# A change to a kernel

A Trainium2 kernel in raw Bass. Each change is traced through the code before it is run; then its result is given, and at the end why.

## The inputs

From the reference program:

~~~python
D_MODEL = 1024
BATCH = 1
SEQ = 256
DEPTH = 1
SSD_INNER = D_MODEL
SSD_HEAD_DIM = 64
SSD_HEADS = SSD_INNER // SSD_HEAD_DIM
SSD_GROUPS = 4
SSD_STATE = 128
SSD_CHUNK = 128
SSD_CONV = 4
SSD_BC = SSD_GROUPS * SSD_STATE
SSD_CONV_CH = SSD_INNER + 2 * SSD_BC
DT_MIN = 0.001
DT_MAX = 0.1
ATT_HEAD_DIM = 64
ATT_HEADS = D_MODEL // 128
ATT_INNER = ATT_HEADS * ATT_HEAD_DIM
Q_BLOCK = 128
N_GROUPS = 4
EXPERTS_PER_GROUP = 4
N_EXPERTS = N_GROUPS * EXPERTS_PER_GROUP
TOP_K = 2
EXPERT_FF = D_MODEL // 2
IN_SIZES = (SSD_INNER, SSD_CONV_CH, SSD_HEADS, ATT_INNER, ATT_INNER, ATT_INNER, ATT_HEADS, D_MODEL, D_MODEL)
N_IN = sum(IN_SIZES)
N_MOD = 6
DEEPNORM_ALPHA = (2 * DEPTH) ** 0.25
DEEPNORM_BETA = (8 * DEPTH) ** -0.25
LN_EPS = 1e-5
DEPTH_2 = 2
HEAD_DIM = 64
ROPE_THETA = 10000.0
NORM_EPS = 1e-6
QUERY_BLOCK = 128
N_MEM = 256
SWA_HEADS = 8
SWA_KV_HEADS = 2
SWA_WINDOW = 128
NSA_HEADS = 8
NSA_KV_GROUPS = 2
NSA_CMP_BLOCK = 32
NSA_CMP_STRIDE = 16
NSA_SEL_BLOCK = 64
def setup_inputs(seed=0):
    out = dict(first_inputs(seed))
    for name, value in second_inputs(seed + 1).items():
        if name != "x":
            out[name + "_2"] = value
    return out
def setup_inputs(seed=0):
    import zlib
    import numpy as np
    out = dict(_drawn_inputs(seed))
    spreads = {}
    factors = {'b_mod': 3.553,
     'conv_b': 5.441,
     'd_skip': 3.688,
     'ssd_norm_w': 4.55,
     'b_router_group': 6.046,
     'b_router_expert': 8.0,
     'swa_sinks_2': 3.651,
     'nsa_pe_k_2': 8.0,
     'mla_q_norm_2': 3.851,
     'norm_xattn_2': 3.464}
    for name, (base, spread) in spreads.items():
        noise = np.random.default_rng([zlib.crc32(name.encode()), seed]).standard_normal(out[name].shape)
        drawn = base * np.exp(spread * noise) if base else spread * noise
        out[name] = jnp.asarray(drawn.astype(out[name].dtype))
    for name, factor in factors.items():
        out[name] = (out[name] * factor).astype(out[name].dtype)
    return out
~~~

## The kernel

This version passes the check below. Parts that the changes do not touch are left out, as marked.

~~~python
from contextlib import ExitStack
import numpy as np
import concourse.bass as bass
from concourse import mybir
F32 = mybir.dt.float32
F32R = mybir.dt.float32r
I32 = mybir.dt.int32
ALU = mybir.AluOpType
ACT = mybir.ActivationFunctionType
AX_X = mybir.AxisListType.X
P = 128
SEQ = 256
TB = SEQ // P
D = 1024
KD = D // P
HALF = 512
# ... lines 17 to 19 left out
SSD_HEADS, SSD_P, SSD_GROUPS, SSD_N = 16, 64, 4, 128
SSD_R = SSD_HEADS // SSD_GROUPS
CONV_TILES = (D + 2 * SSD_GROUPS * SSD_N) // P
CONV_K = 4
FOX_HEADS = 8
# ... lines 25 to 35 left out
LAYERS = 2
HEADS, HD = 8, 64
# ... lines 38 to 40 left out
MLA_Q, MLA_KV, MLA_QK, MLA_ROPE = 384, 256, 96, 32
XH, XD = 4, 128
# ... lines 43 to 48 left out
IN_ORDERS = ([1, 0, 2, 3, 4, 5], [0, 1, 2, 4, 3, 5])
PAIRED = (0, 2)
SLOTS = 3
SLOT = KD * HALF
# ... lines 53 to 55 left out
    def __init__(self, ap, full, free, given=0):
        self.ap, self.full, self.free, self.given = ap, full, free, given
        self.start, self.per, self.uses, self.total = {}, {}, {}, given
    def begin(self, part, per_round):
        self.part, self.start[part], self.per[part], self.uses[part] = part, self.total, per_round, {}
# ... lines 61 to 69 left out
    def nth(self, part, name, rnd=0):
        return self.start[part] + rnd * self.per[part] + self.uses[part][rnd if part == "layer" else 0].index(name) + 1
class Steps:
    def __init__(self, eng, sem):
        self.eng, self.sem, self.base, self.n, self.rnd, self.per = eng, sem, 0, 0, 0, 0
    def begin(self, rnd, per):
        self.n, self.rnd, self.per = 0, rnd, per
    def done(self, ins):
        ins.then_inc(self.sem, 1)
        self.n += 1
    def settle(self):
        self.eng.wait_ge(self.sem, self.base + self.rnd * self.per + self.n)
# ... lines 82 to 85 left out
class Named:
    def __init__(self, sem, **parts):
        self.sem, self.parts, self.start, total = sem, {}, {}, 0
        for part, (rounds, names) in parts.items():
            self.parts[part], self.start[part] = names, total
            total += rounds * len(names[0] if isinstance(names, tuple) else names)
        self.total = total
    def at(self, part, name, rnd=0):
        names = self.parts[part]
        if isinstance(names, tuple):
# ... lines 96 to 104 stand in the diff
LAYER_CHUNKS = ([f"in{i}" for i in IN_ORDERS[0]] + ["g0", "qb", "kvb", "g1", "g2", "cmp", "g3", "g4", "g5"]
                + ["bra", "brb", "brc", "memk", "out0", "out1", "memv", "xq", "xo"]
                + [f"gu{i}" for i in range(KFF // 2)] + [f"fd{i}" for i in range(6)])
FOX_STEPS = [("fox", pp, qb) for pp in range(2) for qb in range(TB)]
# ... lines 109 to 116 left out
FILLERS = {("fox", 0, 0): ("gs0", 0), ("fox", 0, 1): ("gs0", 1)}
# ... lines 118 to 121 left out
    done = sum(GATE_PARTS_AT[:n])
# ... lines 123 to 125 left out
FIRST_SPLIT = [f"xbc{i}" for i in range(4)] + ["q", "k", "v", "z0", "z1", "ga0", "ga1"]
SPLIT = ["bra", "brb", "brc", "memk", "out0", "out1", "memv", "xq", "xo"] + [f"gu{i}" for i in range(KFF // 2)] + [f"fd{i}" for i in range(6)]
SPLITS = ([f"in{i}" for i in IN_ORDERS[0]] + ["g0a", "g0"] + SPLIT[:-1] + ["next in0", "fd5"], [f"in{i}" for i in IN_ORDERS[1][1:]] + ["g0a", "g0"] + SPLIT)
# ... lines 129 to 149 left out
def place_chunks():
    place, at, landed = {}, 0, [0] * SLOTS
    for part, (rounds, names) in PARTS.items():
# ... lines 153 to 160 left out
        landed = [a + rounds * b for a, b in zip(landed, per)]
        at += rounds * len(names)
    return place
PLACE = place_chunks()
# ... lines 165 to 169 left out
def two_blocks(nc, t, out):
    with ExitStack() as ctx, nc.allow_non_contiguous_dma(reason="small vectors turned onto partitions"):
        def sb(name, shape, dt=F32):
            return ctx.enter_context(nc.sbuf_tensor(name, shape, dt))
        def sem(name):
            return ctx.enter_context(nc.semaphore(name))
        ring_at = -(-nc.sbuf_base // 32) * 32
        ring = sb("ring", [P, SLOTS, SLOT])
        x_rows = sb("x_rows", [P, TB, D])
        h_rows_at = -(-nc.sbuf_base // 32) * 32
        h_rows = sb("h_rows", [P, TB, D])
        h_t_at = -(-nc.sbuf_base // 32) * 32
        h_t = sb("h_t", [P, KD, SEQ])
        ident = sb("ident", [P, P])
        tri = sb("tri", [P, SEQ])
# ... lines 185 to 195 left out
        stage = sb("stage", [P, P])
        c_col = sb("c_col", [P, KD])
        c_act = sb("c_act", [P, KD])
        conv_col = sb("conv_col", [P, CONV_TILES * (CONV_K + 1) + KD])
        bias24 = sb("bias24", [P, SSD_HEADS + FOX_HEADS])
        a_log_b = sb("a_log_b", [P, SSD_HEADS])
        d_skip_b = sb("d_skip_b", [P, SSD_HEADS])
        sp = sb("sp", [P, 6, TB, SSD_HEADS + FOX_HEADS])
# ... lines 204 to 233 left out
        strip_head = sb("strip_head", [P, 1])
        arena_at = -(-nc.sbuf_base // 32) * 32
        arena = sb("arena", [P, ARENA])
        ring_r = nc.alloc_sbuf_tensor_at("ring_r", [P, SLOTS, SLOT], F32R, offset=ring_at)
        first_low = nc.alloc_sbuf_tensor_at("first_low", [P, KD, SEQ], F32R, offset=h_rows_at)
# ... lines 239 to 249 left out
        at = 0
        mod = view(at, 6, D)
        xs = view(at, TB, SSD_HEADS, SSD_P)
        at += 6 * D
        b_mod = view(at, 1, 2 * D)
# ... lines 255 to 272 left out
        BIAS_ROW = P - (len(MOD_CHUNKS) - len(MOD_FIRST)) * (HALF // P)
# ... lines 274 to 300 left out
        at = 0
# ... lines 302 to 340 left out
        at = S_AT + 3072
# ... lines 342 to 362 left out
        first_high = view_r("first_high", 6 * D + CONV_TILES * SEQ, KD, SEQ)
# ... lines 364 to 368 left out
        o_low = {"a": view_r("oa_low", LAT_AT - 1024, KF, SEQ), "b": view_r("ob_low", SLOT, KF, SEQ), "c": view_r("oc_low", ROT_AT, KF, SEQ)}
# ... lines 370 to 376 left out
            return Bank(ap, sem(f"{name}_full"), sem(f"{name}_free"))
        G0, G1 = bank("g0", 0, 1), bank("g1", 1, 1)
        S, PT = bank("s", 2, 2), bank("p", 4, 2)
# ... lines 380 to 386 stand in the diff
            if i in MOD_SUMMED and i != 4:
                return (S, PT)[MOD_SUMMED.index(i) % 2]
            if i in (4, 5):
                return G[5 - i]
            if i < len(MOD_FIRST):
                return (S, G0, PT, G1)[i]
            return G[i % 2]
# ... lines 394 to 397 left out
        def mod_cols(i):
            return mod[:, i // 2, i % 2 * HALF:(i % 2 + 1) * HALF]
        def banks_of(part, tag):
            return (S, PT) if part == "layer" and tag in ASIDE else G
# ... lines 402 to 404 left out
        landed = [sem(f"landed{s}") for s in range(SLOTS)]
        in_x, in_small, in_ln, in_stage, in_route = (sem(n) for n in ("in_x", "in_small", "in_ln", "in_stage", "in_route"))
        in_c, in_vec = sem("in_c"), sem("in_vec")
        consts = sem("consts")
# ... lines 409 to 411 left out
        conv_done, conv_tanhed = sem("conv_done"), sem("conv_tanhed")
        angle_ready, sines_ready = sem("angle_ready"), sem("sines_ready")
        sums_exp, forget_ready = sem("sums_exp"), sem("forget_ready")
# ... lines 415 to 424 stand in the diff
        expert_landed = [sem(f"expert_landed_{name}") for name in PAIR_CHUNKS]
        pick_ready, pick_g_ready = sem("pick_ready"), sem("pick_g_ready")
        expert_tanhed = sem("expert_tanhed")
        z_tanhed = sem("z_tanhed")
        norms = ["mix", "qn", "kvn", "mem", "xattn", "ffn"]
        x_ready = Named(sem("x_ready"), mid=(1, ["x0", "x1"]), layer=(LAYERS, ["ffn0", "ffn1"]))
# ... lines 431 to 433 left out
        squares = Named(sem("squares"), first=(1, ["gy0", "gy1"]), layer=(LAYERS, norms), last=(1, ["out0", "out1"]))
        var_ready = Named(sem("var_ready"), first=(1, ["h", "gy0", "gy1", "ln1_0", "h2_0", "ln1_1", "h2_1"]), mid=(1, ["ln2"]), layer=(LAYERS, norms), last=(1, ["out0", "out1"]))
        rstd_ready = Named(sem("rstd_ready"), first=(1, ["h", "gy0", "gy1", "ln1_0", "h2_0", "ln1_1", "h2_1"]), mid=(1, ["ln2"]), layer=(LAYERS, norms), last=(1, ["out0", "out1"]))
        gy_ready = sem("gy_ready")
        rows = Named(sem("rows_ready"), first=(1, ["h_left", "h_right", "gy0", "gy1", "mg0", "mg1", "h2_0", "h2_1"]),
                     layer=(LAYERS, ["swa", "nsa", "twice", "lat", "mk", "blk", "hcv", "mla_v", "ob", "mem", "merged", "xattn"]))
        masked = Named(sem("scores_masked"), first=(1, [step_tag(s) for s in FOX_STEPS]), layer=(LAYERS, [step_tag(s) for s in LAYER_STEPS]))
        probs = Named(sem("probs_ready"), first=(1, [step_tag(s) for s in FOX_STEPS]), layer=(LAYERS, [step_tag(s) for s in LAYER_STEPS]))
# ... lines 442 to 447 left out
        used = {}
        def chunk(eng, part, name, rnd=0):
            slot, count, per = PLACE[part, name]
            eng.wait_ge(landed[slot], count + rnd * per)
            return ring[:, slot, :]
        def high_of(name, rnd):
            return high_w[(name, rnd) if (name, rnd) in high_w else name]
# ... lines 455 to 458 left out
        def keys(w, k, n):
            return w[:, 0:k * n].rearrange("p (k n) -> p k n", n=n)
        block = ctx.enter_context(nc.Block())
        @block.tensor
        def _(pe):
            def claim(b, name, rnd=0):
                v = b.turn(name, rnd)
                if not (isinstance(v, int) and v == 0):
                    pe.wait_ge(b.free, v)
# ... lines 468 to 488 left out
            def weights(part, name, k, n, rnd=0):
                if name in (SPLITS[0] if part == "layer" else FIRST_SPLIT):
                    return split_chunk(name, k, n, rnd, part)
                return keys(chunk(pe, part, name, rnd), k, n)
            def split_chunk(name, k, n, rnd, part="layer"):
                pe.wait_ge(low_ready.sem, low_ready.at(part, *in_round(name, rnd)))
# ... lines 495 to 497 left out
            def product_rows(part, name, tag, lhs, w, nk, lo, n, rnd=0, last=True, blocks=range(TB), midway=None):
                for tb in blocks:
                    b = banks_of(part, tag)[tb]
                    claim(b, tag, rnd)
                    both = passes(lhs, w)
                    for k in range(nk):
                        if midway is not None and tb == blocks[0] and k == nk // 2:
                            midway()
                        for i, (x, a) in enumerate(both):
                            ins = pe.matmul(b.ap[:, 0:n], x[:, k, tb * P:(tb + 1) * P], a[:, k, lo:lo + n],
                                            start=k == 0 and i == 0, stop=k == nk - 1 and i == len(both) - 1)
                    ins.then_inc(b.full, 1)
                if last:
                    used[part, name] = (b, tag)
            def product_turned(part, name, tag, rhs, w, nk, rnd=0, midway=None, second_half=None):
                for f in range(4):
                    b = G[f // 2]
                    if f == 2 and second_half is not None:
                        second_half()
                    if f % 2 == 0:
                        claim(b, tag, rnd)
                    for k in range(nk):
                        if midway is not None and f == 0 and k == nk // 2:
                            midway()
                        both = passes(w, rhs)
                        for i, (a, x) in enumerate(both):
                            ins = pe.matmul(b.ap[:, (f % 2) * SEQ:(f % 2 + 1) * SEQ], a[:, k, f * P:(f + 1) * P], x[:, k, :],
                                            start=k == 0 and i == 0, stop=k == nk - 1 and i == len(both) - 1)
                    if f % 2:
                        ins.then_inc(b.full, 1)
                used[part, name] = (G1, tag)
# ... lines 529 to 553 left out
            def turn_probs(part, step, rnd=0):
# ... lines 555 to 562 left out
                ins.then_inc(PT.full, 1)
            def output_step(part, step, v, rnd=0, width=HD):
                tag, kbs = step_tag(step), keys_of(step) // P
                claim(O, tag, rnd)
                pe.wait_ge(PT.free, PT.nth(part, tag, rnd))
# ... lines 568 to 585 left out
            pe.wait_ge(consts, 1)
            pe.wait_ge(c_ready, 1)
            def modulation(i):
                name, b = MOD_CHUNKS[i], mod_bank(i)
                if i in MOD_SUMMED:
                    pe.wait_ge(mod_parts, MOD_SUMMED.index(i) + 1)
                    claim(b, name)
                    pe.matmul(b.ap[:, 0:HALF], tri[:, P:SEQ], mod_cols(i), start=True, stop=False)
                    used["first", name] = (mod_parts, lambda rnd: MOD_SUMMED.index(i) + 1)
                else:
                    w = keys(chunk(pe, "first", name), KD, HALF)
                    claim(b, name)
                    for k in range(KD):
                        pe.matmul(b.ap[:, 0:HALF], c_act[:, k:k + 1].broadcast_to([P, P]), w[:, k, :], start=k == 0, stop=False)
# ... lines 600 to 632 stand in the diff
                    for i in range(4):
                        ins = pe.transpose(b.ap[:, i * P:(i + 1) * P], piece(4 * j + i), ident[:, :])
                    ins.then_inc(b.full, 1)
            def block_turned(tag, tb):
                for j, b in enumerate((X, O)):
                    pe.wait_ge(b.free, b.nth("first", f"{tag}{tb}{j}"))
            def product_block(name, tb, x):
                b = G[int(name[-1])]
                claim(b, f"{name}b{tb}")
                w = keys(chunk(pe, "first", name), KD, HALF)
# ... lines 643 to 645 left out
                used["first", name] = (b, f"{name}b{tb}")
            pe.wait_ge(in_stage, 16 * 4)
            claim(X, "conv_col")
            n = CONV_TILES * (CONV_K + 1) + KD
            pe.transpose(X.ap[:, 0:n], stage[0:n, :], ident[0:n, 0:n]).then_inc(X.full, 1)
# ... lines 651 to 672 stand in the diff
                    product_turned("first", name, name, x, w, KD)
            modulation(8)
            def gate_half(name, tb):
                product_rows("first", name, name, h_t, keys(chunk(pe, "first", name), KD, HALF), KD, 0, HALF, last=tb == 1, blocks=(tb,))
            for b in G:
# ... lines 678 to 684 left out
            product_wide("first", "att", fox_ot)
# ... lines 686 to 688 left out
            pe.matmul(X.ap[:, 32:64], tri[:, P:SEQ], a_in, start=True, stop=True).then_inc(X.full, 1)
# ... lines 690 to 727 left out
            def inside(c):
# ... lines 729 to 735 left out
                ins.then_inc(PT.full, 1)
# ... lines 737 to 744 left out
            def gy_block(tb):
                pe.wait_ge(rows.sem, rows.at("first", f"gy{tb}"))
                turn_block("gy", tb, lambda k: ssd_y[:, tb, k * P:(k + 1) * P])
            def mg_block(tb):
                pe.wait_ge(rows.sem, rows.at("first", f"mg{tb}"))
# ... lines 750 to 771 left out
            for tb in range(TB):
                pe.wait_ge(rows.sem, rows.at("first", f"h2_{tb}"))
# ... lines 774 to 876 left out
                    pe.wait_ge(x_ready.sem, x_ready.at("layer", f"ffn{r // 2}", l - 1))
# ... lines 878 to 884 left out
            for l in range(LAYERS):
# ... lines 886 to 912 left out
                pe.wait_ge(low_ready.sem, low_ready.at("layer", "g0a", l))
                w = keys(high_of("g0", l), KD, HALF), keys(ring_r[:, PLACE["layer", "g0"][0], :], KD, HALF)
                product_rows("layer", "g0", "g0", (mix_high, mix_low), w, KD, 0, HALF, l,
                             midway=lambda: pe.wait_ge(low_ready.sem, low_ready.at("layer", "g0", l)))
                pe.wait_ge(rows.sem, rows.at("layer", "lat", l))
# ... lines 918 to 928 left out
                pe.wait_ge(rows.sem, rows.at("layer", "twice", l))
                turn_rows("nsc", [pair(kc_twice, 0, i) for i in range(4)], l)
                pe.wait_ge(rows.sem, rows.at("layer", "swa", l))
# ... lines 932 to 967 left out
                    pe.wait_ge(probs.sem, probs.at("layer", step_tag(step), l))
# ... lines 969 to 983 left out
                pe.wait_ge(rows.sem, rows.at("layer", "nsa", l))
# ... lines 985 to 996 left out
                        pe.wait_ge(rows.sem, rows.at("layer", "mla_v", l))
# ... lines 998 to 1005 left out
                        pe.wait_ge(rows.sem, rows.at("layer", "blk", l))
# ... lines 1007 to 1013 left out
                        pe.wait_ge(rows.sem, rows.at("layer", "hcv", l))
# ... lines 1015 to 1024 left out
                        pe.wait_ge(rows.sem, rows.at("layer", "ob", l))
# ... lines 1026 to 1037 left out
                pe.wait_ge(rows.sem, rows.at("layer", "mem", l))
# ... lines 1039 to 1046 left out
                    pe.wait_ge(rows.sem, rows.at("layer", "merged", l))
# ... lines 1048 to 1051 left out
                product_rows("layer", "out0", "out0", (mg_high, h_low), split_chunk("out0", KD, HALF, l), KD, 0, HALF, l,
                             midway=lambda: turned("layer", "mg", 4, l))
# ... lines 1054 to 1056 left out
                pe.wait_ge(rows.sem, rows.at("layer", "xattn", l))
# ... lines 1058 to 1094 left out
                pe.wait_ge(rstd_ready.sem, rstd_ready.at("layer", "ffn", l))
# ... lines 1096 to 1136 left out
        def _(sync):
            last = [None] * SLOTS
            def sources(part, name, rnd):
                def cols(w, lo, n):
# ... lines 1141 to 1169 left out
            def load(part, name, rnd=0):
                slot, before = PLACE[part, name][0], last[PLACE[part, name][0]]
# ... lines 1172 to 1201 left out
            def load_pair(p, q, first=False):
                for j, name in enumerate(PAIR_CHUNKS):
                    where, count = done_with[name]
# ... lines 1205 to 1219 left out
            for s in range(SLOTS):
                where, count = done_with[PAIR_CHUNKS[s]]
# ... lines 1222 to 1233 left out
        def _(pool):
# ... lines 1235 to 1264 left out
            pool.sem_inc(consts, 1)
# ... lines 1266 to 1271 left out
            pool.sem_inc(consts, 1)
# ... lines 1273 to 1280 left out
                pool.wait_ge(var_ready.sem, var_ready.at("first", name))
# ... lines 1282 to 1290 left out
        def _(act):
            st = Steps(act, act_steps)
            act.wait_ge(in_c, 16)
            act.activation(c_act[:, :], c_col[:, :], ACT.Tanh, scale=0.5).then_inc(c_tanh, 1)
            act.dma_start(stage[0:64, :], t["conv_w"][0].rearrange("j (t p) -> (j t) p", p=P)).then_inc(in_stage, 16)
            act.dma_start(stage[64:80, :], t["conv_b"][0].rearrange("(t p) -> t p", p=P)).then_inc(in_stage, 16)
            act.dma_start(stage[80:88, :], t["ssd_norm_w"][0].rearrange("(t p) -> t p", p=P)).then_inc(in_stage, 16)
            act.dma_start(stage[BIAS_ROW:, :], t["b_mod"][0, 2 * D:].rearrange("(t p) -> t p", p=P)).then_inc(in_stage, 16)
            act.dma_start(b_mod[0:1, :, :].rearrange("p a n -> p (a n)"), t["b_mod"][:, 0:2 * D]).then_inc(in_small, 16)
            act.dma_start(x_rows[:, :, :], t["x"][0].rearrange("(b p) n -> p b n", p=P)).then_inc(in_x, 16)
            for dst, src in ((bias24[:, 0:SSD_HEADS], "dt_bias"), (bias24[:, SSD_HEADS:], "forget_b"), (a_log_b[:, :], "a_log"),
                             (d_skip_b[:, :], "d_skip"), (route_b[:, 0:N_GROUPS], "b_router_group"), (route_b[:, N_GROUPS:], "b_router_expert")):
                act.dma_start(dst, t[src].broadcast_to([P, dst.shape[1]])).then_inc(in_vec, 16)
            act.dma_start(pos_i[:, :], t["positions_2"].rearrange("a (b p) -> p (a b)", p=P)).then_inc(in_vec, 16)
            def copy_turned(part, tag, n, dst, rnd=0, size=P):
                for r in range(n):
# ... lines 1307 to 1309 left out
                    act.activation(d, b.ap[0:size, 0:d.shape[1] * SEQ].rearrange("p (k n) -> p k n", n=SEQ), ACT.Copy).then_inc(b.free, 1)
            def take(part, name, dst, func=ACT.Copy, scale=1.0, rnd=0, only=range(2)):
                for i in only:
# ... lines 1313 to 1320 left out
                    act.activation(d, src, func, scale=scale if isinstance(scale, float) else scale[:, i:i + 1]).then_inc(b.free, 1)
# ... lines 1322 to 1324 left out
            def make_high(name, rnd, *free, part="layer"):
                slot, count, per = PLACE[part, name]
                act.wait_ge(landed[slot], count + rnd * per)
                for where, value in free:
                    act.wait_ge(where, value)
                n = chunk_size(name)
                act.activation(high_of(name, rnd)[:, 0:n], ring[:, slot, 0:n], ACT.Copy).then_inc(high_ready.sem, 1)
# ... lines 1332 to 1352 left out
            def attention(part, steps, rnd=0, filler=None, between={}):
                exp_step(part, steps[0], rnd)
                for n, step in enumerate(steps):
# ... lines 1356 to 1360 left out
                    act.wait_ge(PT.full, PT.nth(part, step_tag(step), rnd))
                    act.activation(probs_t[:, 0:nh, 0:kb, :], PT.ap[:, :].rearrange("p (i b n) -> p i b n", i=4, b=2)[:, 0:nh, 0:kb, :], ACT.Copy)\
                        .then_inc(PT.free, 1)
                    if n in between:
                        between[n]()
            def keep_strips(i):
# ... lines 1367 to 1383 stand in the diff
                act.activation(conv_tanh[:, 4 * c:4 * c + 4, :], conv[:, 4 * c:4 * c + 4, :], ACT.Tanh).then_inc(conv_tanhed, 1)
            act.wait_ge(sp_abs, 1)
            act.activation(a_log_b[:, :], a_log_b[:, :], ACT.Exp)
            act.activation(sp[:, 1], sp[:, 1], ACT.Exp, scale=-1.0).then_inc(sp_exp, 1)
            act.wait_ge(sp_one, 1)
            act.activation(sp[:, 3], sp[:, 2], ACT.Ln).then_inc(sp_ln, 1)
            def take_first(name, *how):
                take("first", name, *how)
                if FIRST_SPLIT.index(name) + 2 < len(FIRST_SPLIT):
                    make_high(FIRST_SPLIT[FIRST_SPLIT.index(name) + 2], 0, part="first")
            for i in range(4):
                take_first(f"xbc{i}", lambda j, i=i: xbc_pad[:, 4 * i + 2 * j:4 * i + 2 * j + 2, CONV_K - 1:])
# ... lines 1396 to 1401 left out
            for i in range(2):
                for tb, b in enumerate(G):
                    act.wait_ge(b.full, b.nth("first", f"z{i}"))
                    act.activation(z_silu[:, tb, i * HALF:(i + 1) * HALF], b.ap[:, :], ACT.Tanh, scale=0.5).then_inc(z_tanhed, 1)
# ... lines 1406 to 1410 left out
            def take_gate_half(name, tb):
                b, i = G[tb], int(name[2:])
                act.wait_ge(b.full, b.nth("first", name))
                act.activation(gate_ssd[:, tb, i * HALF:(i + 1) * HALF], b.ap[:, :], ACT.Tanh, scale=0.5).then_inc(b.free, 1)
# ... lines 1415 to 1423 left out
            act.activation(b_rows[:, :, :], O.ap[:, :].rearrange("p (g n) -> p g n", n=SSD_N), ACT.Copy).then_inc(O.free, 1)
# ... lines 1425 to 1429 left out
            act.activation(states[:, :, :], S.ap[:, :].rearrange("p (g n) -> p g n", n=SSD_R * SSD_P), ACT.Copy).then_inc(S.free, 1)
# ... lines 1431 to 1441 left out
            for i, name in enumerate(["ln1_g", "ln1_b", "ln2_g", "ln2_b"]):
                act.dma_start(ln_rows[:, i, :], t[name].broadcast_to([P, D])).then_inc(in_ln, 16)
# ... lines 1444 to 1446 left out
            for i in (6, 7):
                b = mod_bank(i)
                act.wait_ge(b.full, b.nth("first", MOD_CHUNKS[i]))
                act.activation(by_pair(mod_cols(i)), in_pairs(b.ap[:, :]), ACT.Copy).then_inc(b.free, 1)
# ... lines 1451 to 1456 left out
            def layer_vectors(l):
                for lo, name, n in ((G_MIX, "norm_mix_2", KD), (G_XATTN, "norm_xattn_2", KD), (G_MEM, "norm_mem_2", KD), (G_FFN, "norm_ffn_2", KD),
                                    (G_QN, "mla_q_norm_2", 3), (G_KVN, "mla_kv_norm_2", 2)):
                    act.dma_start(stage[lo:lo + n, :], t[name][l].rearrange("(t p) -> t p", p=P)).then_inc(in_layer, 16)
                for lo, name in ((G_PEK, "nsa_pe_k_2"), (G_PEV, "nsa_pe_v_2")):
                    act.dma_start(stage[lo:lo + 16, :], t[name][l].rearrange("(j a) d -> j (a d)", a=2)).then_inc(in_layer, 16)
                act.dma_start(sink_neg[:, :], t["swa_sinks_2"][l].rearrange("(a n) -> a n", a=1).broadcast_to([P, HEADS])).then_inc(in_layer, 16)
# ... lines 1464 to 1466 left out
            def take_tokens(at_q):
                for j, b in enumerate((MO, MX)):
                    act.wait_ge(b.full, at_q)
                    act.activation(taken_t[:, 4 * j:4 * j + 4, :], b.ap[:, :].rearrange("p (k n) -> p k n", n=P), ACT.Copy).then_inc(b.free, 1)
# ... lines 1471 to 1473 left out
            with act.Fori(0, n_pairs) as q:
                act.wait_ge(M0.full, M0.nth("moe", "gate", q))
                act.activation(expert_t[:, 0, :], M0.ap[:, :], ACT.Tanh, scale=0.5).then_inc(expert_tanhed, 1)
                act.wait_ge(M1.full, M1.nth("moe", "turned", q))
                act.activation(pick_t[:, 0, :], M1.ap[:, 0:SEQ], ACT.Copy).then_inc(M1.free, 1)
                take_tokens(MO.nth("moe", "taken", q))
            for l in range(LAYERS):
                def done(tag):
                    b = banks_of("layer", tag)[1]
                    return b.full, b.nth("layer", tag, l)
# ... lines 1484 to 1492 left out
                    act.wait_ge(x_ready.sem, x_ready.at("layer", "ffn1", l - 1))
# ... lines 1494 to 1497 left out
                act.wait_ge(rstd_ready.sem, rstd_ready.at("layer", "mix", l))
                def make_first_gate_high(free):
                    slot, count, per = PLACE["layer", "g0"]
# ... lines 1501 to 1505 left out
                def take_in(i):
                    if i in PAIRED:
                        take("layer", f"in{i}", lambda tb: proj[:, tb, IN_AT[i]:IN_AT[i + 1]].rearrange("p (r f d) -> p f r d", f=2, d=HD),
                             scale=mix_scale[:, 0, :], rnd=l)
# ... lines 1510 to 1520 left out
                act.wait_ge(var_ready.sem, var_ready.at("layer", "qn", l))
# ... lines 1522 to 1537 left out
                def make_gate_high(name, q):
                    slot, count, per = PLACE["layer", name]
# ... lines 1540 to 1548 left out
                act.wait_ge(rows.sem, rows.at("layer", "swa", l))
# ... lines 1550 to 1564 left out
                    act.wait_ge(masked.sem, masked.at("layer", step_tag(step), l))
# ... lines 1566 to 1591 left out
                        act.wait_ge(rows.sem, rows.at("layer", "mla_v", l))
# ... lines 1593 to 1651 left out
                act.wait_ge(x_ready.sem, x_ready.at("layer", f"ffn{tb}", LAYERS - 1))
                act.activation(h_rows[:, tb, :], x_rows[:, tb, :], ACT.Square, accum_out=square_sum[:, tb:tb + 1]).then_inc(squares.sem, 1)
        @block.vector
        def _(dve):
# ... lines 1656 to 1658 left out
            def across(v, n):
                return v.unsqueeze(1).broadcast_to([v.shape[0], n, v.shape[1]])
# ... lines 1661 to 1670 left out
                        dve.wait_ge(x_high.sem, x_high.at("layer", f"{tag}{k // 2}", rnd))
# ... lines 1672 to 1679 left out
            def make_low(name, part="layer", rnd=0):
                n, slot = chunk_size(name), PLACE[part, name][0]
                dve.wait_ge(high_ready.sem, high_ready.at(part, *in_round(name, rnd)))
                dve.tensor_tensor(ring_r[:, slot, 0:n], ring[:, slot, 0:n], high_of(name, rnd)[:, 0:n].bitcast(F32), ALU.subtract).then_inc(low_ready.sem, 1)
# ... lines 1684 to 1704 left out
            def scale_shift(v, scale, shift):
                st.done(dve.tensor_tensor(v, v, across(scale, TB), ALU.mult))
                st.settle()
                return dve.tensor_tensor(v, v, across(shift, TB), ALU.add)
            def mask_step(part, step, rnd=0):
# ... lines 1710 to 1712 left out
                scale = {"mla": MLA_QK, "x": XD}.get(kind, HD) ** -0.5
# ... lines 1714 to 1785 left out
            dve.tensor_scalar(c_act[:, :], c_act[:, :], 0.5, None, ALU.mult).then_inc(c_ready, 1)
            def add_modulation(i):
                slot, count, _ = PLACE["first", MOD_CHUNKS[i]]
                w, total = keys(ring[:, slot, :], KD, HALF), mod_cols(i)
                dve.wait_ge(landed[slot], count)
                for k in range(KD):
                    if k == 0:
                        ins = dve.tensor_scalar(total, w[:, k, :], c_act[:, k:k + 1], None, ALU.mult)
                    else:
                        ins = dve.scalar_tensor_tensor(total, w[:, k, :], c_act[:, k:k + 1], total, ALU.mult, ALU.add)
                    if k < KD - 1:
                        st.done(ins)
                        st.settle()
                ins.then_inc(mod_parts, 1)
# ... lines 1800 to 1811 stand in the diff
            dve.tensor_copy(conv_col[:, nc_:], X.ap[:, nc_:nc_ + KD]).then_inc(X.free, 1)
            dve.wait_ge(in_x, 16)
# ... lines 1814 to 1835 stand in the diff
            dve.wait_ge(sp_exp, 1)
            dve.tensor_scalar(sp[:, 2], sp[:, 1], 1.0, None, ALU.add).then_inc(sp_one, 1)
            dve.wait_ge(sp_one, 1)
            st.done(dve.tensor_scalar(sp[:, 4], sp[:, 2], -1.0, None, ALU.add))
            st.settle()
            st.done(dve.tensor_scalar(sp[:, 5], sp[:, 4], 0.0, None, ALU.is_equal))
            st.settle()
            st.done(dve.tensor_tensor(sp[:, 4], sp[:, 4], sp[:, 5], ALU.add))
            st.settle()
            st.done(dve.reciprocal(sp[:, 4], sp[:, 4]))
            st.done(dve.tensor_tensor(sp[:, 5], sp[:, 5], sp[:, 1], ALU.mult))
            st.settle()
            st.done(dve.tensor_tensor(sp[:, 4], sp[:, 4], sp[:, 1], ALU.mult))
            st.settle()
            dve.wait_ge(sp_ln, 1)
            st.done(dve.tensor_tensor(sp[:, 3], sp[:, 3], sp[:, 4], ALU.mult))
            st.settle()
            st.done(dve.tensor_tensor(sp[:, 3], sp[:, 3], sp[:, 5], ALU.add))
            st.settle()
            st.done(dve.scalar_tensor_tensor(sp[:, 5], sp[:, 0], 0.0, sp[:, 3], ALU.max, ALU.add))
            st.settle()
            st.done(dve.tensor_copy(dt_a[:, 0], sp[:, 5, :, 0:SSD_HEADS]))
# ... lines 1858 to 1864 stand in the diff
                for j in range(CONV_K):
                    for tile in range(4 * c, 4 * c + 4):
                        tap = xbc_pad[:, tile, j:j + SEQ]
                        w = conv_col[:, j * CONV_TILES + tile:j * CONV_TILES + tile + 1]
# ... lines 1869 to 1903 left out
            dve.wait_ge(consts, 1)
# ... lines 1905 to 1939 left out
            for half in range(2):
                for tb, b in enumerate(G):
                    d = gate_att[:, tb, half * HALF:(half + 1) * HALF]
                    dve.wait_ge(b.full, b.nth("first", f"att{half}"))
# ... lines 1944 to 1947 left out
            dve.tensor_tensor(dt_a[:, 4], X.ap[:, 32:64].rearrange("p (t h) -> p t h", t=TB), dt_a[:, 2], ALU.subtract).then_inc(X.free, 1)
# ... lines 1949 to 1979 left out
                dve.wait_ge(squares.sem, squares.at("first", f"gy{tb}"))
                dve.tensor_scalar(var_in[:, one_tb], square_sum[:, one_tb], 1.0 / D, LN_EPS, ALU.mult, ALU.add).then_inc(var_ready.sem, 1)
                dve.wait_ge(rstd_ready.sem, rstd_ready.at("first", f"gy{tb}"))
# ... lines 1983 to 2012 left out
            for tb in range(TB):
                for i, b in enumerate(G):
                    cols = half_of(i)
# ... lines 2016 to 2029 left out
            def joined(tb, i):
                b, cols = G[i], half_of(i)
# ... lines 2032 to 2034 left out
            def summed(tb, i):
                cols = half_of(i)
# ... lines 2037 to 2043 left out
                dve.wait_ge(rstd_ready.sem, rstd_ready.at("first", f"ln1_{tb}"))
# ... lines 2045 to 2053 left out
                dve.wait_ge(rstd_ready.sem, rstd_ready.at("first", f"h2_{tb}"))
# ... lines 2055 to 2173 left out
            with dve.Fori(0, n_pairs) as q:
# ... lines 2175 to 2185 left out
                for half, b in enumerate((MO, MX)):
                    cols = slice(half * HALF, (half + 1) * HALF)
# ... lines 2188 to 2203 left out
            def gained(half):
                cols = slice(half * HALF, (half + 1) * HALF)
# ... lines 2206 to 2211 left out
            def scaled(half):
                cols = slice(half * HALF, (half + 1) * HALF)
# ... lines 2214 to 2231 left out
            for l in range(LAYERS):
                if l:
                    mix_low_half(l, 1)
                dve.wait_ge(squares.sem, squares.at("layer", "mix", l))
                dve.tensor_scalar(var_in[:, :], square_sum[:, :], 1.0 / D, RMS_EPS, ALU.mult, ALU.add).then_inc(var_ready.sem, 1)
                dve.wait_ge(rstd_ready.sem, rstd_ready.at("layer", "mix", l))
# ... lines 2238 to 2270 left out
                dve.wait_ge(rows.sem, rows.at("layer", "swa", l))
# ... lines 2272 to 2278 left out
                for half, name in enumerate(("g0a", "g0")):
                    slot, part = PLACE["layer", "g0"][0], slice(half * SLOT // 2, (half + 1) * SLOT // 2)
                    dve.wait_ge(high_ready.sem, high_ready.at("layer", name, l))
                    dve.tensor_tensor(ring_r[:, slot, part], ring[:, slot, part], high_of("g0", l)[:, part].bitcast(F32), ALU.subtract).then_inc(low_ready.sem, 1)
                st.done(rms_rows("layer", "qn", MLA_Q, RMS_EPS, lambda tb: proj[:, tb, C_QA:C_KV], lambda tb: lat[:, tb, 0:MLA_Q], l))
                rms_rows("layer", "kvn", MLA_KV, RMS_EPS, lambda tb: proj[:, tb, C_KV:C_KR], lambda tb: lat[:, tb, MLA_Q:], l).then_inc(rows.sem, 1)
# ... lines 2285 to 2291 left out
                dve.wait_ge(rows.sem, rows.at("layer", "nsa", l))
# ... lines 2293 to 2305 left out
                def make_blocks():
# ... lines 2307 to 2309 left out
                    for v in range(2):
                        for half in range(2):
                            lanes = slice(HD * half, HD * half + HD)
# ... lines 2313 to 2349 left out
                    dve.wait_ge(probs.sem, probs.at("layer", step_tag(step), l))
# ... lines 2351 to 2438 left out
                        rms_rows("layer", "mem", D, RMS_EPS, lambda tb: mem_rows[:, tb, :], lambda tb: mem_rows[:, tb, :], l).then_inc(rows.sem, 1)
# ... lines 2440 to 2454 left out
                rms_rows("layer", "xattn", D, RMS_EPS, lambda tb: x_rows[:, tb, :], lambda tb: h_rows[:, tb, :], l).then_inc(rows.sem, 1)
# ... lines 2456 to 2470 left out
                dve.wait_ge(squares.sem, squares.at("layer", "ffn", l))
                dve.tensor_scalar(var_in[:, :], square_sum[:, :], 1.0 / D, RMS_EPS, ALU.mult, ALU.add).then_inc(var_ready.sem, 1)
                dve.wait_ge(rstd_ready.sem, rstd_ready.at("layer", "ffn", l))
# ... lines 2474 to 2563 left out
~~~

## The check

Each version is built for the chip and then run in the instruction-level simulator with its race detector on. The run must end, and the outputs must be finite and agree with the reference within bounds. A version can fail by a data race, a semaphore race, a deadlock, NaN or inf, wrong values, a read of memory that it has not written, or a refusal by the build. The simulator fills memory that was never written with NaN and refuses most reads of bytes that still belong to an earlier tile.

## Change 1, to the kernel above

~~~diff
--- before.py
+++ after.py
@@ -96,9 +96,9 @@
             return self.start[part] + rnd * len(names[0]) + names[rnd].index(name) + 1
         return self.start[part] + rnd * len(names) + names.index(name) + 1
 MOD_CHUNKS = [f"mod{i}" for i in range(6 * D // HALF)]
-MOD_FIRST = [MOD_CHUNKS[i] for i in (0, 2, 1, 3)]
+MOD_FIRST = [MOD_CHUNKS[i] for i in (2, 0, 3, 1)]
 MOD_SUMMED = [8, 9, 10, 11, 4]
-FIRST_CHUNKS = (MOD_FIRST + ["dtf"] + [f"xbc{i}" for i in range(4)] + ["q", "k", "v", "z0", "z1", "ga0", "ga1", "mod8", "gs0", "mod9", "mod10", "att",
+FIRST_CHUNKS = (MOD_FIRST + ["xbc0", "dtf"] + [f"xbc{i}" for i in range(1, 4)] + ["q", "k", "v", "z0", "z1", "ga0", "ga1", "mod8", "gs0", "mod9", "mod10", "att",
                 "mod11", "gs1", "mod4", "mod5", "so0", "so1", "o0", "o1", "mod6", "mod7"])
 PAIR_CHUNKS = ["gate0", "gate1", "up0", "up1", "down0", "down1"]
 GATE_CHUNKS = [f"g{i}" for i in range(6)]
@@ -380,7 +380,7 @@
         O, X = bank("o", 6, 1), bank("x", 7, 1)
         G, BANKS = (G0, G1), {"G0": G0, "G1": G1, "S": S, "P": PT, "O": O, "X": X}
         ASIDE = ("in1", "bra1", "brb1", "brc1", "out1", "memv", "xo1")
-        MOD_ORDER = range(len(MOD_FIRST))
+        dt_lanes, group_sel = mod[:, 4, 0:SEQ], mod[:, 5, 0:24]
         def mod_bank(i):
             if i in (9, 10):
                 return G[i - 9]
@@ -415,10 +415,10 @@
         seg_exp, seg_cut, decay_ready = sem("seg_exp"), sem("seg_cut"), sem("decay_ready")
         conv_ready, xdt_ready = sem("conv_ready"), sem("xdt_ready")
         route_in, route_out = sem("route_in"), sem("route_out")
-        high_ready = Named(sem("high_ready"), first=(1, FIRST_SPLIT), layer=(LAYERS, SPLITS))
-        low_ready = Named(sem("low_ready"), first=(1, FIRST_SPLIT), layer=(LAYERS, SPLITS))
+        high_ready = Named(sem("high_ready"), first=(1, ["xbc0a"] + FIRST_SPLIT), layer=(LAYERS, SPLITS))
+        low_ready = Named(sem("low_ready"), first=(1, ["xbc0a"] + FIRST_SPLIT), layer=(LAYERS, SPLITS))
         x_high = Named(sem("x_high"), layer=(LAYERS, SPLIT_X))
-        first_low_ready = sem("first_low_ready")
+        first_low_ready, dt_lanes_ready = sem("first_low_ready"), sem("dt_lanes_ready")
         ff_high_ready, ff_low_ready = sem("ff_high_ready"), sem("ff_low_ready")
         gate_tanhed, ff_used = sem("gate_tanhed"), sem("ff_used")
         picked_ready, rounds_ready, sums_cleared, alpha_ready = sem("picked_ready"), sem("rounds_ready"), sem("sums_cleared"), sem("alpha_ready")
@@ -600,33 +600,36 @@
                     used["first", name] = (b, name)
                 modulation_end(i)
             def modulation_end(i):
-                name, b = MOD_CHUNKS[i], mod_bank(i)
-                if i == MOD_ORDER[0]:
-                    pe.wait_ge(in_small, 16)
-                    pe.wait_ge(in_stage, 16 * 4)
-                if i < len(MOD_FIRST):
-                    ins = pe.matmul(b.ap[:, 0:HALF], tri[0:1, P:SEQ], b_mod[0:1, 0, i * HALF:(i + 1) * HALF], start=False, stop=True)
-                else:
-                    for j in range(HALF // P):
-                        row = BIAS_ROW + (i - len(MOD_FIRST)) * (HALF // P) + j
-                        ins = pe.matmul(b.ap[:, j * P:(j + 1) * P], ident[BIAS_ROW:, row:row + 1].broadcast_to([P - BIAS_ROW, P]), stage[BIAS_ROW:, :],
-                                        start=False, stop=j == HALF // P - 1)
+                b = mod_bank(i)
+                for j in range(HALF // P):
+                    row = BIAS_ROW + (i - len(MOD_FIRST)) * (HALF // P) + j
+                    ins = pe.matmul(b.ap[:, j * P:(j + 1) * P], ident[BIAS_ROW:, row:row + 1].broadcast_to([P - BIAS_ROW, P]), stage[BIAS_ROW:, :],
+                                    start=False, stop=j == HALF // P - 1)
                 ins.then_inc(b.full, 1)
             def mod_strips(i):
                 name, b = MOD_CHUNKS[i], mod_bank(i)
+                biased = i < len(MOD_FIRST)
+                claim(b, f"{name}s")
+                if biased:
+                    pe.wait_ge(in_small, 16)
+                    pe.matmul(b.ap[0:32, 0:HALF], tri[0:1, P:P + 32], b_mod[0:1, 0, i * HALF:(i + 1) * HALF], start=True, stop=False)
                 w = keys(chunk(pe, "first", name), KD, HALF)
-                claim(b, f"{name}s")
                 for k in range(KD):
                     lanes = slice(32 * (k % 4), 32 * (k % 4) + 32)
-                    ins = pe.matmul(b.ap[lanes, 0:HALF], c_act[:, k:k + 1].broadcast_to([P, 32]), w[:, k, :], start=k < 4, stop=k >= 4)
+                    ins = pe.matmul(b.ap[lanes, 0:HALF], c_act[:, k:k + 1].broadcast_to([P, 32]), w[:, k, :],
+                                    start=k < 4 and not (biased and k == 0), stop=k >= 4)
                 ins.then_inc(b.full, 1)
                 used["first", name] = (b, f"{name}s")
             def strips_sum(i):
                 b = mod_bank(i)
                 claim(b, MOD_CHUNKS[i])
                 pe.wait_ge(consts, 2)
-                pe.matmul(b.ap[:, 0:HALF], strip_head[:, 0:1].broadcast_to([P, P]), mod_cols(i), start=True, stop=False)
-                modulation_end(i)
+                summed = i < len(MOD_FIRST)
+                ins = pe.matmul(b.ap[:, 0:HALF], strip_head[:, 0:1].broadcast_to([P, P]), mod_cols(i), start=True, stop=summed)
+                if summed:
+                    ins.then_inc(b.full, 1)
+                else:
+                    modulation_end(i)
             def turn_block(tag, tb, piece):
                 for j, b in enumerate((X, O)):
                     claim(b, f"{tag}{tb}{j}")
@@ -651,22 +654,39 @@
             def h_half(half):
                 pe.wait_ge(rows.sem, rows.at("first", ("h_left", "h_right")[half]))
                 turn_rows("h", [lambda tb, k=k: h_rows[:, tb, k * P:(k + 1) * P] for k in range(4 * half + 4)], first=2 * half)
+            mod_strips(2)
             mod_strips(0)
-            mod_strips(2)
+            strips_sum(2)
+            mod_strips(3)
             strips_sum(0)
-            strips_sum(2)
             mod_strips(1)
+            strips_sum(3)
             h_half(0)
             strips_sum(1)
-            mod_strips(3)
-            strips_sum(3)
             h_half(1)
             turned("first", "h", 4)
             w = chunk(pe, "first", "dtf")[:, 0:KD * 24].rearrange("p (k n) -> p k n", n=24)
-            product_rows("first", "dtf", "dtf", h_t, w, KD, 0, 24)
+            claim(S, "dtfs")
+            for k in range(KD):
+                ins = pe.matmul(S.ap[32 * (k % 4):32 * (k % 4) + 24, 0:SEQ], w[:, k, :], h_t[:, k, :], start=k < 4, stop=k >= 4)
+            ins.then_inc(S.full, 1)
+            used["first", "dtf"] = (S, "dtfs")
+            def lanes_sum():
+                pe.wait_ge(dt_lanes_ready, 1)
+                claim(PT, "dtf")
+                for tb in range(TB):
+                    ins = pe.matmul(PT.ap[:, tb * HALF:tb * HALF + 24], dt_lanes[:, tb * P:(tb + 1) * P], group_sel, start=True, stop=True)
+                ins.then_inc(PT.full, 1)
+            def right_half():
+                pe.wait_ge(first_low_ready, 2)
+                pe.wait_ge(low_ready.sem, low_ready.at("first", "xbc0"))
+            x = first_high, first_low
             pe.wait_ge(first_low_ready, 1)
-            for name in FIRST_SPLIT:
-                w, x = weights("first", name, KD, HALF), (first_high, first_low)
+            pe.wait_ge(low_ready.sem, low_ready.at("first", "xbc0a"))
+            w = keys(high_of("xbc0", 0), KD, HALF), keys(ring_r[:, PLACE["first", "xbc0"][0], :], KD, HALF)
+            product_turned("first", "xbc0", "xbc0", x, w, KD, midway=right_half, second_half=lanes_sum)
+            for name in FIRST_SPLIT[1:]:
+                w = weights("first", name, KD, HALF)
                 if name in ("v", "z0", "z1", "ga0", "ga1"):
                     product_rows("first", name, name, x, w, KD, 0, HALF)
                 else:
@@ -1367,17 +1387,22 @@
                 b = mod_bank(i)
                 act.wait_ge(b.full, b.nth("first", f"{MOD_CHUNKS[i]}s"))
                 act.activation(mod_cols(i), b.ap[:, 0:HALF], ACT.Copy).then_inc(b.free, 1)
-            for i in (0, 2, 1):
+            def make_first_high(half):
+                slot, count, _ = PLACE["first", "xbc0"]
+                part = slice(half * SLOT // 2, (half + 1) * SLOT // 2)
+                act.wait_ge(landed[slot], count)
+                act.activation(high_of("xbc0", 0)[:, part], ring[:, slot, part], ACT.Copy).then_inc(high_ready.sem, 1)
+            for i in (2, 0, 3, 1):
                 keep_strips(i)
             for r in range(4):
                 if r == 2:
-                    keep_strips(3)
-                    make_high("xbc0", 0, part="first")
+                    make_first_high(0)
                 b = (X, O)[r % 2]
                 act.wait_ge(b.full, b.nth("first", f"h{r}"))
                 for dst in (h_t, first_high):
                     ins = act.activation(dst[:, 2 * r:2 * r + 2, :], b.ap[:, :].rearrange("p (k n) -> p k n", n=SEQ), ACT.Copy)
                 ins.then_inc(b.free, 1)
+            make_first_high(1)
             make_high("xbc1", 0, (rows.sem, rows.at("first", "h_right")), part="first")
             def conv_gate(c):
                 act.wait_ge(conv_done, c + 1)
@@ -1800,12 +1825,19 @@
             def take_modulation(i):
                 b = mod_bank(i)
                 dve.wait_ge(b.full, b.nth("first", MOD_CHUNKS[i]))
-                plus = 0.0 if i // 2 in (0, 3) else 1.0
+                plus = 0.0 if i // 2 == 3 else 1.0
                 dst, src = mod_cols(i), b.ap[:, 0:HALF]
                 if i // 2 == 4:
                     dst, src = by_pair(dst), in_pairs(src)
                 dve.tensor_scalar(dst, src, plus, None, ALU.add).then_inc(b.free, 1)
             dve.wait_ge(c_ready, 1)
+            dve.wait_ge(consts, 1)
+            st.done(dve.memset(dt_lanes, 0.0))
+            st.done(dve.tensor_copy(group_sel, ident[:, 0:24]))
+            for g in range(1, 4):
+                st.settle()
+                st.done(dve.tensor_tensor(group_sel, group_sel, ident[:, 32 * g:32 * g + 24], ALU.add))
+            st.settle()
             dve.wait_ge(X.full, X.nth("first", "conv_col"))
             nc_ = CONV_TILES * (CONV_K + 1)
             st.done(dve.tensor_scalar(conv_col[:, 0:nc_], X.ap[:, 0:nc_], 0.5, None, ALU.mult))
@@ -1814,22 +1846,38 @@
             layer_norm("first", "h", x_rows, h_rows)
             layer_norm_end("first", "h", x_rows, h_rows)
             for half, name in enumerate(("h_left", "h_right")):
-                cols = slice(half * HALF, (half + 1) * HALF)
-                for i in (half, 2 + half):
-                    take_modulation(i)
-                for i in (half, 2 + half):
-                    dve.wait_ge(mod_bank(i).free, mod_bank(i).nth("first", MOD_CHUNKS[i]))
-                scale_shift(h_rows[:, :, cols], mod[:, 1, cols], mod[:, 0, cols]).then_inc(rows.sem, 1)
-            make_low("xbc0", "first")
-            for b, r in ((X, 2), (O, 3)):
-                dve.wait_ge(b.free, b.nth("first", f"h{r}"))
-            dve.tensor_tensor(first_low[:, :, :], h_t[:, :, :], first_high[:, :, :].bitcast(F32), ALU.subtract).then_inc(first_low_ready, 1)
+                v = h_rows[:, :, half * HALF:(half + 1) * HALF]
+                scale, shift = MOD_CHUNKS[2 + half], MOD_CHUNKS[half]
+                b, b_shift = mod_bank(2 + half), mod_bank(half)
+                dve.wait_ge(b.full, b.nth("first", scale))
+                dve.scalar_tensor_tensor(v, across(b.ap[:, 0:HALF], TB), 1.0, v, ALU.add, ALU.mult).then_inc(b.free, 1)
+                dve.wait_ge(b.free, b.nth("first", scale))
+                dve.wait_ge(b_shift.full, b_shift.nth("first", shift))
+                dve.tensor_tensor(v, v, across(b_shift.ap[:, 0:HALF], TB), ALU.add).then_inc(rows.sem, 1)
+                dve.wait_ge(rows.sem, rows.at("first", name))
+                dve.sem_inc(b_shift.free, 1)
+            for half, name in enumerate(("xbc0a", "xbc0")):
+                for b, r in ((X, 2 * half), (O, 2 * half + 1)):
+                    dve.wait_ge(b.free, b.nth("first", f"h{r}"))
+                tiles = slice(half * KD // 2, (half + 1) * KD // 2)
+                dve.tensor_tensor(first_low[:, tiles, :], h_t[:, tiles, :], first_high[:, tiles, :].bitcast(F32), ALU.subtract).then_inc(first_low_ready, 1)
+                slot, part = PLACE["first", "xbc0"][0], slice(half * SLOT // 2, (half + 1) * SLOT // 2)
+                dve.wait_ge(high_ready.sem, high_ready.at("first", name))
+                dve.tensor_tensor(ring_r[:, slot, part], ring[:, slot, part], high_of("xbc0", 0)[:, part].bitcast(F32), ALU.subtract).then_inc(low_ready.sem, 1)
+            dve.wait_ge(S.full, S.nth("first", "dtfs"))
+            for g in range(4):
+                lanes = slice(32 * g, 32 * g + 24)
+                st.done(dve.tensor_copy(dt_lanes[lanes, :], S.ap[lanes, 0:SEQ]))
+            st.settle()
+            dve.sem_inc(S.free, 1)
+            dve.sem_inc(dt_lanes_ready, 1)
+            make_low("xbc1", "first")
             dve.wait_ge(in_vec, 16 * 7)
-            for tb, b in enumerate(G):
-                dve.wait_ge(b.full, b.nth("first", "dtf"))
-                dve.tensor_tensor(sp[:, 0, tb, :], b.ap[:, 0:24], bias24[:, :], ALU.add).then_inc(b.free, 1)
-            for b in G:
-                dve.wait_ge(b.free, b.nth("first", "dtf"))
+            dve.wait_ge(PT.full, PT.nth("first", "dtf"))
+            st.done(dve.tensor_tensor(sp[:, 0, 0, :], PT.ap[:, 0:24], bias24[:, :], ALU.add))
+            dve.tensor_tensor(sp[:, 0, 1, :], PT.ap[:, HALF:HALF + 24], bias24[:, :], ALU.add).then_inc(PT.free, 1)
+            st.settle()
+            dve.wait_ge(PT.free, PT.nth("first", "dtf"))
             st.done(dve.tensor_scalar(sp[:, 0, :, SSD_HEADS:], sp[:, 0, :, SSD_HEADS:], -1.0, None, ALU.mult))
             st.settle()
             dve.scalar_tensor_tensor(sp[:, 1], sp[:, 0], -1.0, sp[:, 0], ALU.mult, ALU.max).then_inc(sp_abs, 1)
@@ -1858,7 +1906,6 @@
             st.done(dve.tensor_scalar(sp[:, 5, :, SSD_HEADS:], sp[:, 5, :, SSD_HEADS:], HD ** 0.5, None, ALU.mult))
             st.settle()
             dve.scalar_tensor_tensor(dt_a[:, 1], dt_a[:, 0], -1.0, across(a_log_b[:, :], TB), ALU.mult, ALU.mult).then_inc(forget_ready, 1)
-            make_low("xbc1", "first")
             def convolve(c):
                 for b in G:
                     dve.wait_ge(b.free, b.nth("first", f"xbc{c}"))
~~~

### Trace

1. Diff inventory, in order.
 - `MOD_FIRST` becomes chunks 2, 0, 3, 1. `xbc0` is loaded before `dtf`.
 - `dt_lanes`, `group_sel` are placed in `mod[:, 4]` and `mod[:, 5]`. `MOD_ORDER` goes.
 - `high_ready` and `low_ready` gain `"xbc0a"`; `dt_lanes_ready` is new.
 - PE: the bias of chunks 0 to 3 moves into `mod_strips`; `strips_sum` stops there; `dtf` becomes four strips in S and a sum in PT; `xbc0` starts on half its operands.
 - ACT: `keep_strips` runs 2, 0, 3, 1; `make_first_high` runs in two halves.
 - DVE: `group_sel` is built; scale and shift are read from PSUM; `first_low` is written in halves; the `dtf` lanes are copied; `make_low("xbc1")` is earlier.

2. Chunk order against slots. The names run mod2, mod0, mod3, mod1, xbc0, dtf. PE asks in the order `mod_strips(2)`, `(0)`, `(3)`, `(1)`, then `dtf`, then `xbc0`. Does `dtf` before `xbc0` on PE block a load? `xbc0` needs a slot released by an earlier mod chunk, and so does `dtf`; neither waits for the other. The body of `place_chunks` is left out, but the dependence closes with three slots.

3. Bias in the strips. For i=2, `b` is PT. The bias matmul writes `b.ap[0:32, 0:HALF]` with `start=True`; k=0 then has `start = k < 4 and not (biased and k == 0)` = False and adds to it. k=1, 2, 3 start in partitions 32, 64, 96. Does one of these starts clear quadrant 0's bits? The Trainium skill's PSUM page says that a first matmul clears the bank only over the 32-partition quadrants it writes, so it does not. `strip_head` then sums the strips, by its use one row of each, which counts the bias once. `stop=summed` needs no bias matmul.

4. Bank turns. S: mod0s, mod0, dtfs. PT: mod2s, mod2, dtf. G1: mod3s, mod3. G0: mod1s, mod1. Each turn has one `full` and one `free` increment: ACT `keep_strips`, then DVE. For mod0 the increment is `dve.sem_inc(b_shift.free, 1)`, after a wait for the `rows` increment of the reading instruction, so the read has completed. For dtfs it is `dve.sem_inc(S.free, 1)` after `st.settle()`. Counts agree.

5. Does the PE order deadlock? `h_half(0)` needs `h_left`, which needs the sums of 2 and 0; both are issued before. `h_half(1)` needs `h_right`, which needs sums 3 and 1; both precede it. ACT takes strips 2, 0, 3, 1 before the h banks. `right_half` waits for `first_low_ready` 2 and `xbc0` low, which DVE issues before it waits for S. `lanes_sum` at f=2 waits for `dt_lanes_ready`, and DVE gets there from S.full, already issued. No cycle appears.

6. `dt_lanes` and `group_sel`: who writes first? DVE waits `consts` 1, memsets `dt_lanes`, copies `ident[:, 0:24]`, adds columns 32, 64 and 96, settling each time. Partition 32g+j then has a one at column j. The lane copies write 24 partitions at 0, 32, 64, 96; the other eight of each group stay zero. PE reads after `dt_lanes_ready`, incremented after a settle. All bytes are written. A later `add_modulation(8)` overlaps `dt_lanes`; its call site is left out, but any DVE call after the wait on PT.full for `dtf` is ordered.

7. `high_ready` counts: xbc0a 1, xbc0 2, xbc1 3. ACT increments in `make_first_high(0)`, `make_first_high(1)`, `make_high("xbc1")`, the same order. In-place low halves: DVE rewrites ring elements 0..2047 while ACT may read 2048..4095; disjoint. PE's k=0..3 use the first half, and `midway` at k=4 of f=0 waits for the rest.

8. The split `first_low` write. The new lines are `for b, r in ((X, 2 * half), (O, 2 * half + 1)): dve.wait_ge(b.free, ...)`, then a write of `first_low[:, tiles, :]`. Half 0 waits for h0 and h1; the removed block waited for `((X, 2), (O, 3))`, that is h2 and h3. Is anything else living under `first_low`? `first_low = nc.alloc_sbuf_tensor_at(... offset=h_rows_at)`, and `h_rows` is allocated at that offset. So they are the same bytes.

9. Extents. `first_low` is [P, 8, 256], 2048 elements per partition. Tiles 0..3 are elements 0..1023. `h_rows` is [P, 2, 1024], so elements 0..1023 are all of row block tb=0, both left columns 0..511 and right columns 512..1023. The half of the tiles is not the half of the columns.

10. Who still reads block 0? PE's `h_half(1)` waits for `rows` at `h_right` and then transposes `h_rows[:, tb, k*P:(k+1)*P]` for k=4..7, tb=0 and 1, into turns h2 and h3. For tb=0 these are elements 512..1023, inside the range that DVE's half-0 write replaces.

11. Is that write ordered after those transposes? DVE's order is: `h_right` add with `.then_inc(rows.sem, 1)`; `dve.wait_ge(rows.sem, rows.at("first", name))`; `dve.sem_inc(b_shift.free, 1)`; waits for X.free of h0 and O.free of h1; the subtract. ACT gives h0 and h1 after `h_half(0)`, which needs only `h_left`. So the same `rows` increment releases both PE's transposes and DVE's overwrite. No wait on h2 or h3, and no wait on PE's later progress, stands between. The waits for h2 and h3 come only in half 1, after the half-0 write has been issued.

12. Does an indirect chain help? The inputs of the subtract are `h_t` and `first_high` tiles 0..3, produced by ACT from h0 and h1. The preceding PSUM waits concern sums 3 and 1, both before `h_half(1)` on PE. None follows the h2 or h3 transposes. The overlap on SBUF stays unordered: a PE read against a DVE write. The half-1 write, elements 1024..2047, waits for h2 and h3 and is ordered.

13. Weighing. Banks, counts, the new selector and the half-weight waits all close. The open fault is the DVE write of `first_low[:, 0:4, :]` over `h_rows[:, 0, :]` while PE may still transpose its right columns. No schedule orders the pair, so a race detector should report it; wrong numbers would be only its consequence. The forecast is a data race.

Verdict before the run: it fails with a data race (chance of passing: 5 in 100).

### Result

The version failed with a data race.

~~~text
RaceCondition: Single-core race (core 0)
WRITE(first_low_50) without proper synchronization with prior op READ(h_rows) which is PE instruction #50, but this WRITE is only synchronized with PE instructions through #49.
Prior Instruction I-152 :  PE Matmult wait:S[x_free]>=2 out=[dt.float32@ps_x_set:[[512, 128], [1, 128]]] in=[dt.float32@ident_set:[[128, 128], [1, 128]], dt.float32@h_rows_set+512:[[2048, 128], [1, 128]]] start_tensor_calc=True stop_tensor_calc=True is_transpose=True tile_size=(128, 128) tile_position=(0, 0) 
Current Instruction I-10509 : DVE TensorTensor wait:S[o_free]>=1 out=[dt.float32r@first_low_50_set:[[2048, 128], [1, 1024]]] in=[dt.float32@h_t_set:[[2048, 128], [1, 1024]], dt.float32@first_high_60_set:[[2048, 128], [1, 1024]]] op=AluOpType.subtract  update:S[first_low_ready]++1
~~~

## Trying a fix

Steps 9 to 11 found it: the WRITE is the half-0 subtract into `first_low` elements 0..1023, and the READ at `h_rows` +512, PE #50, belongs to `h_half(1)`. The repair must wait for turns h2 and h3 on `full`, since only PE's reads matter.

~~~diff
--- before.py
+++ after.py
@@ -1857,4 +1857,6 @@
                 dve.wait_ge(rows.sem, rows.at("first", name))
                 dve.sem_inc(b_shift.free, 1)
+            for b, r in ((X, 2), (O, 3)):
+                dve.wait_ge(b.full, b.nth("first", f"h{r}"))
             for half, name in enumerate(("xbc0a", "xbc0")):
                 for b, r in ((X, 2 * half), (O, 2 * half + 1)):
~~~

PE increments `full` for h2 and h3 after the transposes that read the right columns, so both now precede the half-0 write. The waits add no increment. No cycle forms: PE needs only `h_right` and ACT's release of h0 and h1 for those turns, and both come without the subtract. Half 0 still skips ACT's copies of h2 and h3. The left-out placement of the high halves could hide a second race; that is the main risk. Chance of passing: 85 in 100.

The patched version passed the check.

The run confirms that waiting on `full` of h2 and h3 closes the race; the patched version was not run on a chip. The patch cures the fault. It gives up overlap of the half-0 subtracts, the `xbc0a` weight one included, with the right-half transposes; that one could stand before the waits. The try's "must wait ... on `full`" is too strong: waits on `free`, as before the change, would order the write too.

## Why change 1 failed

The deciding rule, aliased bytes with no wait between, comes from the code and the message. Before the change the subtract waited until ACT had drained h2 and h3.

A chip would be exposed too: the Trainium skill's overview calls unsynchronised concurrent access a real hazard. By the code, ACT's release of h1 frees O both for PE's h3 transposes and for the DVE write. The damage was not run.

The trace in hindsight. The forecast was right, and steps 9 to 11 decided it. The recount agrees, as 4 × 256 = 1024. Step 2 rested on the omitted `place_chunks`, step 3 on the omitted `strip_head` values, and step 10 on the omitted `turn_rows`; the message confirms the last for its first transpose. The patched version keeps the other new code shown here, so the simulator accepts the bias strips, the `dtf` lanes, the bank turns and the half-weight waits that steps 3 to 7 closed.

To carry over. When a write into an aliased buffer is split into halves, map each half onto the old tenant's layout and check that its waits cover every remaining read or write of those bytes, not only the producers of its own operands.
